# A change to a kernel

A Trainium2 kernel in raw Bass. Each change is traced through the code before it is run; then its result is given, and at the end why.

## The inputs

From the reference program:

~~~python
D_MODEL = 1024
BATCH = 1
SEQ = 512
DEPTH = 2
HEAD_DIM = 64
A_HEADS = 8
A_KV_HEADS = 2
B_HEADS = 8
B_KV_HEADS = 2
IDX_HEADS = 8
IDX_DIM = 64
WINDOW = 128
BLOCK = 128
TOPK_MAX = 256
ROPE_THETA = 10000.0
D_FF = ((-(-8 * D_MODEL // 3)) + 255) // 256 * 256
ALPHA = (2.0 * DEPTH) ** 0.25
BETA = (8.0 * DEPTH) ** -0.25
A_Q = A_HEADS * HEAD_DIM
A_KV = A_KV_HEADS * HEAD_DIM
B_Q = B_HEADS * HEAD_DIM
B_KV = B_KV_HEADS * HEAD_DIM
I_Q = IDX_HEADS * IDX_DIM
I_K = IDX_DIM
I_W = IDX_HEADS
_PIECES = [A_Q, A_KV, A_KV, B_Q, B_KV, B_KV, I_Q, I_K]
SPLITS = [int(v) for v in np.cumsum(_PIECES)]
D_IN = SPLITS[-1] + I_W
kernel_name = "hybrid_swa_sink_dsa_deepnorm_adaln"
_drawn_inputs = setup_inputs
def setup_inputs(seed: int = 0) -> dict:
    key = jax.random.key(seed)
    ks = jax.random.split(key, 20)
    f32 = jnp.float32
    nrm = lambda k, shape, s: jax.random.normal(k, shape, f32) * s
    x = nrm(ks[0], (BATCH, SEQ, D_MODEL), 1.0)
    c = nrm(ks[1], (BATCH, D_MODEL), 1.0)
    offset = jax.random.randint(ks[2], (BATCH, 1), 0, 1024, dtype=jnp.int32)
    positions = offset + jnp.arange(SEQ, dtype=jnp.int32)[None, :]
    w_ada = nrm(ks[3], (DEPTH, D_MODEL, 6 * D_MODEL), 0.5 * D_MODEL ** -0.5)
    b_ada = nrm(ks[4], (DEPTH, 6 * D_MODEL), 0.01)
    col_scale = np.ones((D_IN,), np.float32)
    col_scale[SPLITS[1]:SPLITS[2]] = BETA
    col_scale[SPLITS[4]:SPLITS[5]] = BETA
    w_in = nrm(ks[5], (DEPTH, D_MODEL, D_IN), D_MODEL ** -0.5) * jnp.asarray(col_scale)
    attn_sinks = nrm(ks[6], (DEPTH, A_HEADS), 1.0)
    g_a = 1.0 + nrm(ks[7], (DEPTH, A_Q), 0.02)
    g_b = 1.0 + nrm(ks[8], (DEPTH, B_Q), 0.02)
    w_o = nrm(ks[9], (DEPTH, A_Q + B_Q, D_MODEL), BETA * (A_Q + B_Q) ** -0.5)
    ln1_g = 1.0 + nrm(ks[10], (DEPTH, D_MODEL), 0.02)
    ln1_b = nrm(ks[11], (DEPTH, D_MODEL), 0.02)
    w_gate = nrm(ks[12], (DEPTH, D_MODEL, D_FF), D_MODEL ** -0.5)
    w_up = nrm(ks[13], (DEPTH, D_MODEL, D_FF), D_MODEL ** -0.5)
    w_down = nrm(ks[14], (DEPTH, D_FF, D_MODEL), BETA * D_FF ** -0.5)
    ln2_g = 1.0 + nrm(ks[15], (DEPTH, D_MODEL), 0.02)
    ln2_b = nrm(ks[16], (DEPTH, D_MODEL), 0.02)
    return {"x": x, "c": c, "positions": positions, "w_ada": w_ada, "b_ada": b_ada,
            "w_in": w_in, "attn_sinks": attn_sinks, "g_a": g_a, "g_b": g_b, "w_o": w_o,
            "ln1_g": ln1_g, "ln1_b": ln1_b, "w_gate": w_gate, "w_up": w_up, "w_down": w_down,
            "ln2_g": ln2_g, "ln2_b": ln2_b}
def setup_inputs(seed=0):
    import zlib
    import numpy as np
    out = dict(_drawn_inputs(seed))
    spreads = {}
    factors = {'attn_sinks': 4.013, 'g_a': 6.032, 'g_b': 5.72}
    for name, (base, spread) in spreads.items():
        noise = np.random.default_rng([zlib.crc32(name.encode()), seed]).standard_normal(out[name].shape)
        drawn = base * np.exp(spread * noise) if base else spread * noise
        out[name] = __import__('jax').numpy.asarray(drawn.astype(out[name].dtype))
    for name, factor in factors.items():
        out[name] = (out[name] * factor).astype(out[name].dtype)
    return out
~~~

## The kernel

This version passes the check below. Parts that the changes do not touch are left out, as marked.

~~~python
from contextlib import ExitStack
import numpy as np
import concourse.bass as bass
from concourse import mybir
F32 = mybir.dt.float32
F32R = mybir.dt.float32r
I32 = mybir.dt.int32
ALU = mybir.AluOpType
ACT = mybir.ActivationFunctionType
P = 128
D_MODEL, SEQ, DEPTH = 1024, 512, 2
HD = 64
HEADS = 8
KV_HEADS = 2
PAIRS = HEADS // KV_HEADS
TOPK = min(256, SEQ // 4)
# ... lines 17 to 20 left out
T = SEQ // P
KD = D_MODEL // P
# ... lines 23 to 25 left out
PW = 1024
CW = (512, 328, 512, 256, 512)
CK = (2, 2, 2, 4, 2)
CP = tuple(KD // k for k in CK)
C0P = tuple(sum(CP[:c]) for c in range(5))
WO_P = sum(CP)
GU_P = (WO_P + 8, WO_P + 8 + 2 * FG[0] + FG[0])
DN_P = (GU_P[0] + 2 * FG[0], GU_P[1] + 2 * FG[1])
NP = DN_P[1] + FG[1]
RING = 4
assert NP % RING == 0 and NP == 92 and D_MODEL == 1024 and SEQ == 512
PHASES = [(C0P[c], CP[c]) for c in range(5)] + [(WO_P, 4), (WO_P + 4, 4)]
# ... lines 38 to 40 left out
BANKS = {0: 0, 1: 4, 2: 0, 3: 0, WO0: 0, WO1: 4, DN00: 0, DN01: 4, DN10: 4, DN11: 0}
GU_BANK = (4, 0)
UNITS = [("A", t) for t in range(T)] + [("B", 0), ("B", 1), ("B", 3), ("B", 2)]
IDX_TILES = (3, 2, 1)
# ... lines 45 to 47 left out
P_RING = 4
QB_BANK = 5
QB_FREE = 40
PT_RING = 4
# ... lines 52 to 67 stand in the diff
CUT = -3.1e38
NEG = -1.0e38
# ... lines 70 to 73 left out
def build_trunk(nc, x, c_col, positions, inv_freq, weights, w_ada, b_ada, ln_col, ln_row, sinks, g_col, out):
    with ExitStack() as ctx:
        def sb(name, shape, dt=F32, on=ctx):
            return on.enter_context(nc.sbuf_tensor(name, shape, dt))
        def sem(name):
            return ctx.enter_context(nc.semaphore(name))
        bank = [ctx.enter_context(nc.psum_tensor(f"bank{i}", [P, 512], F32)) for i in range(8)]
        w_raw = sb("w_raw", [P, RING, PW])
        w_hi = sb("w_hi", [P, RING, PW], F32R)
        w_lo = sb("w_lo", [P, RING, PW], F32R)
        xs = sb("xs", [P, T, D_MODEL])
        hT_hi = sb("hT_hi", [P, KD, SEQ], F32R)
        hT_lo = sb("hT_lo", [P, KD, SEQ], F32R)
        scratch = sb("scratch", [P, PW])
        ada_w = sb("ada_w", [P, RING, PW])
        ada_acc = sb("ada_acc", [P, 2, PW])
        gt_row = sb("gt_row", [P, D_MODEL])
        g_row = sb("g_row", [P, D_MODEL])
        b_row = sb("b_row", [P, D_MODEL])
        ident = sb("ident", [P, P])
        ones = sb("ones", [P, P])
# ... lines 95 to 98 left out
        modb = sb("modb", [P, 6 * DEPTH, KD])
        mod = sb("mod", [P, 6 * DEPTH, KD])
# ... lines 101 to 116 left out
        with ExitStack() as att:
            pq = sb("pq", [P, 2, T, 512], on=att)
            pk = sb("pk", [P, T, 256], on=att)
            v_b = sb("v_b", [P, T, P + HD], on=att)
            v_a = sb("v_a", [P, T, P + HD], on=att)
            wi = sb("wi", [P, T, HEADS], on=att)
            qT = sb("qT", [P, 2, PAIRS, SEQ], on=att)
            kiT = sb("kiT", [P, SEQ], on=att)
# ... lines 125 to 131 stand in the diff
        with ExitStack() as ffn:
            gu_hi = sb("gu_hi", [P, FG[0], SEQ], F32R, on=ffn)
# ... lines 134 to 150 left out
        piece_used = sem("piece_used")
        tile_done = sem("tile_done")
# ... lines 153 to 158 left out
        proj_evac = sem("proj_evac")
# ... lines 160 to 162 left out
        roped = sem("roped")
        roped_dve = sem("roped_dve")
# ... lines 165 to 168 left out
        qk_transposed = sem("qk_transposed")
        qk_ready = sem("qk_ready")
        idx_scored = sem("idx_scored")
        relu_done = sem("relu_done")
        idx_acc = sem("idx_acc")
# ... lines 174 to 195 left out
        ada_used = sem("ada_used")
        mod_taken = sem("mod_taken")
        mod_reduced = sem("mod_reduced")
        gt_diag = sem("gt_diag")
        gt_spread = sem("gt_spread")
        gt_taken = sem("gt_taken")
# ... lines 202 to 212 left out
        def slot(l, p):
            return (l * NP + p) % RING
        def place(q, t):
            return WO0_ORDER.index(t) if q == WO0 else t
        def wait_phase(eng, l, q, t):
            if place(q, t) < T - 1:
                eng.wait_ge(tile_done, l * 33 + 3 * q + place(q, t) + 1)
            else:
                eng.wait_ge(piece_used, used(l, PHASES[q][0] + PHASES[q][1] - 1))
# ... lines 222 to 225 left out
        def at_tile(stage, t):
            return T * stage + t + 1
# ... lines 228 to 234 stand in the diff
            return 8 * l + u + 1
        def at_z(l, q, t):
            return 24 * l + 4 * (q - WO0) + t + 1
# ... lines 238 to 244 stand in the diff
            return bank[3 + n % 2] if n < QB_FREE else bank[(QB_BANK, 3, 4)[(n - QB_FREE) % 3]]
        def on_dve(u, h):
# ... lines 247 to 256 left out
            i = 8 * u + h - n
            return None if i < 0 else (i // 8, i % 8)
# ... lines 259 to 265 stand in the diff
            heads, (v, a, b) = rope_views(c, t)
            n = HD // 2
            def over_heads(table, d0, d1):
                return table[:, t, d0:d1].unsqueeze(1).to_broadcast([P, heads, d1 - d0])
            engine.tensor_tensor(b[:, :, 0:n], v[:, :, n:HD], over_heads(sin_t, 0, n), ALU.mult)
# ... lines 271 to 297 left out
        def _(pool):
            fetched = [2 * KD]
            def ada_fetch(upto):
                while fetched[0] < upto:
                    n = fetched[0]
                    if n >= RING:
                        pool.wait_ge(ada_used, n - RING + 1)
                    pool.dma_start(ada_w[:, n % RING, :], w_ada[n // KD, n % KD]).then_inc(ada_in[n % RING], 16)
                    fetched[0] += 1
# ... lines 307 to 311 left out
            def rope(l, c, t):
                pool.wait_ge(proj_evac, at_chunk(l, c, t))
                if at_roped(l, c, t) > 1:
                    pool.wait_ge(roped, at_roped(l, c, t) - 1)
                rotate(nc.gpsimd, c, t).then_inc(rotated, 1)
                pool.wait_ge(rotated, at_roped(l, c, t))
                rotate_sum(nc.gpsimd, c, t).then_inc(roped, 1)
# ... lines 319 to 350 left out
            nc.gpsimd.memset(ones[:], 1.0).then_inc(consts, 1)
# ... lines 352 to 358 left out
            for l in range(DEPTH):
# ... lines 360 to 362 left out
                for t in range(T):
                    rope(l, 0, t)
                    if l == 0:
                        ada_fetch(3 * KD + t + 1)
                pool.wait_ge(roped, at_roped(l, 0, T - 1))
                for g in range(KV_HEADS):
                    other = slice((1 - g) * HD, (2 - g) * HD)
# ... lines 370 to 380 stand in the diff
                        rsqrt(l, (i - LAG_ROOT) // 8)
                    if i in AFFINE_AT and l > 0:
                        affine(2 * l, AFFINE_AT.index(i))
                    if i in GAIN_AT:
                        gain(l, GAIN_AT.index(i))
# ... lines 386 to 403 left out
        def _(pe):
            nc.tensor.sem_inc(piece_used, RING)
            def wait_piece(l, p):
                pe.wait_ge(hi_ready, converted(l, p))
                pe.wait_ge(lo_ready, converted(l, p))
            def split_product(dst, a_hi, a_lo, b_hi, b_lo, first, last):
                pe.matmul(dst, a_hi, b_hi, start=first, stop=False)
                pe.matmul(dst, a_hi, b_lo, start=False, stop=False)
                return pe.matmul(dst, a_lo, b_hi, start=False, stop=last)
            def transpose_x(stage, t, b0):
# ... lines 414 to 420 left out
                    pe.wait_ge(h_scaled_act, at_tile(stage, t - 2))
                for k in range(KD):
# ... lines 423 to 434 stand in the diff
                pe.wait_ge(gt_diag, 2 * l + which + 1)
                for half in range(2):
                    m = pe.matmul(bank[b + half][:], ones[:], scratch[:, half * 512:(half + 1) * 512],
                                  start=True, stop=True)
                m.then_inc(gt_spread, 1)
            def accumulate(l, q, j0, j1, a_hi, a_lo, nk, width, wait_tile):
                p0, n = PHASES[q]
                for j in range(j0, j1):
                    wait_piece(l, p0 + j)
                    s = slot(l, p0 + j)
                    for t in range(T):
                        if j == 0:
                            wait_tile(t)
                        rows = slice(t * P, (t + 1) * P)
# ... lines 449 to 458 left out
            def finish_tile(l, q, t, a_hi, a_lo, wait_tile):
                p0, n = PHASES[q]
                rows = slice(t * P, (t + 1) * P)
# ... lines 462 to 476 left out
            def project_first(l):
                p0, n = PHASES[0]
                for pair in range(2):
                    for j in range(n):
# ... lines 481 to 483 left out
                        for t in (2 * pair, 2 * pair + 1):
# ... lines 485 to 488 left out
                            rows = slice(t * P, (t + 1) * P)
# ... lines 490 to 494 left out
                            if t == T - 1:
                                m.then_inc(piece_used, 1)
                            elif j == n - 1:
                                m.then_inc(tile_done, 1)
                        if pair == 0 and j == 1:
                            transpose_x(2 * l, T - 1, 4)
            def project(l, c, j0, j1):
                def wait_tile(t):
                    if c == 1:
                        pe.wait_ge(h_scaled_dve, scaled_dve(2 * l, T - 1))
                        pe.wait_ge(h_scaled_act, at_tile(2 * l, T - 1))
# ... lines 506 to 511 stand in the diff
                    pe.wait_ge(yT_hi, at_unit(l, n))
                    pe.wait_ge(yT_lo, at_unit(l, n))
                elif kind == "qb":
# ... lines 515 to 545 stand in the diff
                n = 8 * u + h
                if n < 2:
                    pe.wait_ge(qk_ready, at_chunk(l, 3, T - 1))
                    pe.wait_ge(proj_evac, at_chunk(l, 3, T - 1))
                else:
                    pe.wait_ge(masked, at_head(l, u, h) - (2 if n < QB_FREE else 3))
                if n == QB_FREE:
                    pe.wait_ge(proj_evac, at_chunk(l, 4, T - 1))
                if kind == "B" and h == 0:
                    pe.wait_ge(qk_ready, at_chunk(l, 4, t))
# ... lines 556 to 558 left out
                pe.matmul(s_bank(n)[:, 0:hi - lo], qT[:, a, h // 2, t * P:(t + 1) * P],
                          kT[:, a, h % 2, lo:hi], start=True, stop=True).then_inc(scored, 1)
# ... lines 561 to 568 stand in the diff
                for b in range((hi - lo) // P):
                    m = pe.transpose(bank[6 + h % 2][:, b * P:(b + 1) * P],
                                     prob[:, n % P_RING, b * P:(b + 1) * P], ident[:])
                m.then_inc(p_transposed, 1)
            def head_values(l, u, h):
# ... lines 574 to 576 left out
                if h == 0:
                    if u >= 2:
                        pe.wait_ge(y_ready, at_unit(l, u - 2))
                    else:
                        pe.wait_ge(proj_evac, at_chunk(l, 3, T - 1))
# ... lines 582 to 595 left out
            def project_qb(l, t, j):
                p = PHASES[4][0] + j
                if t == 0:
                    wait_piece(l, p)
                if j == 0 and t > 0:
                    pe.wait_ge(proj_evac, at_chunk(l, 4, t - 1))
                rows = slice(t * P, (t + 1) * P)
                s = slot(l, p)
                for kk in range(CK[4]):
                    k = j * CK[4] + kk
                    cols = slice(kk * CW[4], (kk + 1) * CW[4])
                    m = split_product(bank[QB_BANK][:], hT_hi[:, k, rows], hT_lo[:, k, rows],
                                      w_hi[:, s, cols], w_lo[:, s, cols], k == 0, k == KD - 1)
                if t == T - 1:
                    m.then_inc(piece_used, 1)
                elif j == CP[4] - 1:
                    m.then_inc(tile_done, 1)
            def out_first(l, t):
                p0, n = PHASES[WO0]
# ... lines 615 to 619 left out
                rows = slice(t * P, (t + 1) * P)
                for j in range(n):
# ... lines 622 to 629 left out
                    if t == WO0_ORDER[-1]:
                        m.then_inc(piece_used, 1)
                if t != WO0_ORDER[-1]:
                    m.then_inc(tile_done, 1)
            def attention(l):
                in_bank2 = ("chunk", 3)
                for i in range(64 + LAG_Y):
# ... lines 637 to 640 left out
                    if i in QB_STEPS:
                        project_qb(l, QB_STEPS.index(i) // CP[4], QB_STEPS.index(i) % CP[4])
                    if 0 <= i - LAG_V < 64:
                        head_values(l, (i - LAG_V) // 8, (i - LAG_V) % 8)
# ... lines 645 to 651 stand in the diff
                        in_bank2 = ("y", (i - LAG_Y) // 8)
            def gate_up(l, g):
                s0 = slot(l, GU_P[g])
# ... lines 655 to 694 left out
            def down(l, g, half):
                q = DN00 + 2 * g + half
                last = (g, half) == (1, 1)
                def wait_tile(t):
# ... lines 699 to 709 left out
                    elif q == DN10:
                        pe.wait_ge(z_done, at_z(l, DN01, t))
                        if t == T - 1:
                            pe.wait_ge(mod_taken, 6 * DEPTH)
# ... lines 714 to 718 left out
                if not last:
                    accumulate(l, q, 2 if q == DN00 else 0, PHASES[q][1], gu_hi, gu_lo, 2, 512, wait_tile)
                    return
                accumulate(l, q, 0, PHASES[q][1] - 4, gu_hi, gu_lo, 2, 512, wait_tile)
# ... lines 723 to 726 left out
            reduce_mod(0, 0)
            reduce_mod(1, 1)
            for t in range(T - 1):
                transpose_x(0, t, 4)
# ... lines 731 to 757 stand in the diff
                    if l == 0 and t == 3:
                        pe.wait_ge(mod_taken, 5)
                out_first(l, WO0_ORDER[2])
                pe.wait_ge(masked, at_head(l, 7, 7))
                wait_pT(pe, l, 7, 6)
                wait_pT(pe, l, 7, 7)
# ... lines 764 to 769 stand in the diff
                    if t == 0:
                        pe.wait_ge(z_done, at_z(l, WO0, T - 1))
# ... lines 772 to 780 left out
        def _(act):
            conv = [0]
            def convert(l, upto):
                while conv[0] < min(l * NP + upto, DEPTH * NP):
                    p = conv[0]
                    if WO_P <= p % NP < WO_P + 8:
                        act.wait_ge(weight_gained, 8 * l + p % NP - WO_P + 1)
                    else:
                        act.wait_ge(raw_in[p % RING], 16 * (p // RING + 1))
                    act.wait_ge(piece_used, p + 1)
                    nc.scalar.activation(w_hi[:, p % RING, :], w_raw[:, p % RING, :], ACT.Copy).then_inc(hi_ready, 1)
                    conv[0] += 1
            def build_h(stage, t, b0, upto):
# ... lines 794 to 812 left out
                nc.scalar.activation(hT_hi[:, :, t * P:(t + 1) * P],
                                     scratch[:].rearrange("p (k s) -> p k s", k=KD), ACT.Copy).then_inc(h_hi, 1)
            def evacuate(l, c, t):
# ... lines 816 to 826 stand in the diff
                    if l > 0:
                        act.wait_ge(qk_transposed, at_chunk(l - 1, 3, t))
                    for d in range(2):
                        nc.scalar.activation(pk[:, t, d * HD:(d + 1) * HD], src[:, 0:HD], ACT.Copy)
                    nc.scalar.activation(pk[:, t, P:2 * P], src[:, HD:HD + P], ACT.Copy)
                    nc.scalar.activation(v_b[:, t, 0:P], src[:, HD + P:HD + 2 * P], ACT.Copy)
                    nc.scalar.activation(v_b[:, t, P:P + HD], src[:, HD + P:2 * HD + P], ACT.Copy)
                    nc.scalar.activation(wi[:, t, :], src[:, HD + 2 * P:HD + 2 * P + HEADS], ACT.Copy,
                                         scale=HEADS ** -0.5 * HD ** -0.5).then_inc(proj_evac, 1)
                else:
                    act.wait_ge(qk_transposed, at_chunk(l, 1, t))
# ... lines 838 to 871 stand in the diff
                act.wait_ge(masked, at_head(l, u, h))
                p = prob[:, n % P_RING, 0:hi - lo]
                nc.scalar.activation(p, p, ACT.Exp, scale=-1.0, bias=nmax[:, u % 2, h:h + 1],
                                     accum_out=rowsum[:, u % 2, h:h + 1]).then_inc(probs, 1)
            def copy_p(l, u, h):
                lo, hi = keys_of(UNITS[u])
                act.wait_ge(p_transposed, at_head(l, u, h))
                if before := back(u, h, PT_RING):
                    act.wait_ge(av_done, at_head(l, *before))
# ... lines 881 to 895 left out
            def split_y(l, u):
# ... lines 897 to 899 left out
                nc.scalar.activation(hT_hi[:, k0:k0 + 4, t * P:(t + 1) * P],
                                     bank[2][:].rearrange("p (k s) -> p k s", k=4), ACT.Copy).then_inc(yT_hi, 1)
            def attention(l):
                for i in range(64 + LAG_SPLIT):
# ... lines 904 to 912 left out
                    if i - 1 in QB_STEPS[CP[4] - 1::CP[4]]:
                        evacuate(l, 4, QB_STEPS.index(i - 1) // CP[4])
                    for lag, part in ((LAG_NORM, square_y), (LAG_SCALE, scale_y), (LAG_SPLIT, split_y)):
# ... lines 916 to 922 stand in the diff
                p0 = GU_P[g]
                f0 = gu_before(l, g)
                s0 = slot(l, p0)
                with act.Fori(0, FG[g] // 2) as i:
                    for f in range(2):
                        act.wait_ge(piece_used, i * 4 + used(l, p0 + 2 * f))
                        nc.scalar.activation(silu_g[:, f, :], bank[GU_BANK[g] + 2 * f][:], ACT.Silu)\
                            .then_inc(gate_read, 1)
                        for j in (2 * f + 4, 2 * f + 5):
                            s = (s0 + j) % RING
                            act.wait_ge(raw_in[s], i * 16 + 16 * ((l * NP + p0 + j) // RING + 1))
                            act.wait_ge(piece_used, i * 4 + (l * NP + p0 + j + 1))
                            nc.scalar.activation(w_hi[:, s, :], w_raw[:, s, :], ACT.Copy).then_inc(hi_ready, 1)
# ... lines 936 to 942 left out
            for dst, src in ((modb[:], b_ada), (lnc[:], ln_col), (gcol[:], g_col)):
                act.dma_start(dst, src).then_inc(small_in, 16)
            act.dma_start(nsink[:], sinks.to_broadcast([P, DEPTH, HEADS])).then_inc(small_in, 16)
# ... lines 946 to 952 left out
            for l in range(DEPTH):
                for c in range(2):
# ... lines 955 to 980 stand in the diff
                for t in range(2):
                    build_h(2 * l + 1, t, 0, 0)
                convert(l, GU_P[0] + 3)
# ... lines 984 to 996 left out
        def _(dve):
# ... lines 998 to 1004 left out
            def convert(l, upto):
                while conv[0] < min(l * NP + upto, DEPTH * NP):
                    p = conv[0]
                    dve.wait_ge(hi_ready, p + 1)
                    if WO_P + 4 <= p % NP < WO_P + 8:
                        dve.wait_ge(weight_gained, 8 * l + p % NP - WO_P + 1)
                        dve.wait_ge(lo_ready, p)
                    nc.vector.tensor_tensor(w_lo[:, p % RING, :], w_raw[:, p % RING, :],
                                            w_hi[:, p % RING, :].bitcast(F32), ALU.subtract).then_inc(lo_ready, 1)
                    conv[0] += 1
            def ada_group(g, k0=0, k1=KD):
                for k in range(k0, k1):
                    n = g * KD + k
                    if k > 0:
                        dve.wait_ge(ada_used, n)
                    ada_piece(n, k, g)
            def ada_piece(n, k, g):
# ... lines 1022 to 1025 left out
                if k == 0:
                    if g >= 2:
                        dve.wait_ge(mod_reduced, g - 1)
                    nc.vector.tensor_scalar(ada_acc[:, g % 2, :], ada_w[:, n % RING, :], cc[:, 1, 0:1], None,
                                            ALU.mult).then_inc(ada_used, 1)
                else:
# ... lines 1032 to 1040 stand in the diff
                l, second = stage // 2, stage % 2
                sh, sc = mod[:, 6 * l + 3 * second, :], mod[:, 6 * l + 3 * second + 1, :]
                nc.vector.scalar_tensor_tensor(out=hcoef[:, stage, 0, :], in0=sc, scalar=1.0,
                                               in1=lnc[:, stage, 0, :], op0=ALU.add, op1=ALU.mult)
# ... lines 1045 to 1049 left out
            def gate_diagonal(l, which):
                g = 6 * l + (GT1, GT2)[which]
                if which == 0:
                    dve.wait_ge(roped, at_roped(l, 4, T - 1))
# ... lines 1054 to 1077 left out
            def split_h(stage, t):
                dve.wait_ge(h_hi, at_tile(stage, t))
                cols = slice(t * P, (t + 1) * P)
                nc.vector.tensor_tensor(hT_lo[:, :, cols], scratch[:].rearrange("p (k s) -> p k s", k=KD),
                                        hT_hi[:, :, cols].bitcast(F32), ALU.subtract).then_inc(h_lo, 1)
            def rope(l, c, t):
                dve.wait_ge(proj_evac, at_chunk(l, c, t))
                if at_roped(l, c, t) > 1:
                    dve.wait_ge(roped_dve, at_roped(l, c, t) - 1)
                step(rotate(nc.vector, c, t))
                rotate_sum(nc.vector, c, t).then_inc(roped_dve, 1)
            def add_index_head(l, i, h):
                t = IDX_TILES[i]
# ... lines 1091 to 1097 stand in the diff
                    nc.vector.tensor_scalar(sc, part, weight, None, ALU.mult).then_inc(idx_acc, 1)
                else:
                    nc.vector.scalar_tensor_tensor(out=sc, in0=part, scalar=weight, in1=sc, op0=ALU.mult, op1=ALU.add)\
                        .then_inc(idx_acc, 1)
                dve.wait_ge(idx_acc, n + 1)
                if h == HEADS - 1:
                    own = scores[:, SC_AT[t] + t * P:SC_AT[t] + w]
                    step(nc.vector.tensor_tensor(own, own, band[:, P:2 * P], ALU.add))
                    top_step[t] = steps[0]
# ... lines 1107 to 1119 left out
            def top_rounds(r0, r1):
                for r in range(r0, r1):
                    for t in IDX_TILES:
                        top_max(t)
                    for t in IDX_TILES:
                        top_replace(t)
# ... lines 1126 to 1188 left out
            def residual(l, q, t, first):
                half = (q - WO0) % 2
# ... lines 1191 to 1297 left out
            def attention(l):
                for i in range(64 + LAG_SPLIT):
# ... lines 1300 to 1313 left out
                            copy_p(l, u, h)
                    for lag, part in ((LAG_NORM, norm_y), (LAG_ROOT, ask_root), (LAG_SPLIT, split_y)):
# ... lines 1316 to 1322 stand in the diff
                f0 = gu_before(l, g)
                s0 = slot(l, p0)
                with_ada = (l, g) == (0, 0)
                def low_half(i, j):
                    s = (s0 + j) % RING
                    dve.wait_ge(hi_ready, i * 4 + converted(l, p0 + j))
# ... lines 1329 to 1383 left out
            for l in range(DEPTH):
# ... lines 1385 to 1390 left out
                if l == 0:
                    ada_group(3, 0, 2)
                convert(l, C0P[2] + 2)
                if l == 0:
# ... lines 1395 to 1423 stand in the diff
                convert(l, WO_P + 6)
                for t in WO0_ORDER[:2]:
                    residual(l, WO0, t, True)
                    convert(l, WO_P + 7 + WO0_ORDER.index(t))
# ... lines 1428 to 1435 stand in the diff
                last_tiles(l, WO1, 0)
                feed(l, 0)
# ... lines 1438 to 1482 left out
    for half in range(2):
        cols = slice(half * HALF, (half + 1) * HALF)
# ... lines 1485 to 1504 left out
def kernel(x, c, positions, w_ada, b_ada, w_in, attn_sinks, g_a, g_b, w_o,
# ... lines 1506 to 1515 left out
    rows = np.stack([np.stack([g, b]) for l in range(DEPTH)
                     for g, b in ((ln1_g[l], ln1_b[l]), (ln2_g[l], ln2_b[l]))])
    before = np.concatenate([np.stack([one, zero])[None], rows[:-1]])
# ... lines 1519 to 1541 left out
~~~

## The check

Each version is built for the chip and then run in the instruction-level simulator with its race detector on. The run must end, and the outputs must be finite and agree with the reference within bounds. A version can fail by a data race, a semaphore race, a deadlock, NaN or inf, wrong values, a read of memory that it has not written, or a refusal by the build. The simulator fills memory that was never written with NaN and refuses most reads of bytes that still belong to an earlier tile. The race detector takes semaphore waits and drains, with what follows from them, as order. Queue order serves between TensorE's matmuls and transposes, except in the row-tile case below; on another engine it does not order a compute instruction's write after an earlier compute instruction's read, whatever the distance. It also counts as data races, when nothing orders them, two engines on one PSUM bank and 32-partition quadrant, reads included; two matmuls from different row tiles of one tiling mode into one bank and quadrant; and two Pool instructions in which different Q7 cores both read or both write the same 16 partitions, the cores being counted from each operand's start partition. A wait on an engine's compute instruction covers its earlier compute instructions. Most reads of SBUF or PSUM bytes last written under another tensor's name are refused, padding included.

## Change 1, to the kernel above

~~~diff
--- before.py
+++ after.py
@@ -52,16 +52,18 @@
 DVE_HEADS = (3, 7)
 LAG_T, LAG_V = 3, 5
 LAG_NORM, LAG_ROOT, LAG_SCALE, LAG_Y, LAG_SPLIT = 6, 7, 8, 11, 12
-QB_STEPS = tuple(1 + 7 * n // 3 for n in range(T * CP[4]))
+QB_FRONT = 2
+QB_STEPS = (None,) * QB_FRONT + tuple(1 + 5 * n // 2 for n in range(T * CP[4] - QB_FRONT))
 ROPE_AT = tuple(QB_STEPS[CP[4] * t + CP[4] - 1] + 2 for t in range(T))
 QB_AT = tuple(r + 3 for r in ROPE_AT[:-1]) + (ROPE_AT[-1] + 7,)
-ASIDE_AT = tuple(range(42, 58, 2))
+ASIDE_AT = (12, 18, 24, 30, 42, 46, 50, 54, 64, 65, 66, 67)
+ASIDE_FROM = 3 * KD + 4
 WO_AT = (42, 47, 52, 57)
 GAIN_AT = (39, 44, 49, 54, 58, 60, 62, 64)
-AFFINE_AT = (0, 15, 23, 31)
-EARLY_ROUNDS = 3
-ROUND_TILES = {3 * n: (IDX_TILES if n < 6 else (3, 1)) for n in range(TOPK // 8 - EARLY_ROUNDS)}
-ROUND_TILES.update({41 + 2 * n: (2,) for n in range(TOPK // 8 - EARLY_ROUNDS - 6)})
+AFFINE_AT = (0, 8, 18, 28)
+EARLY_ROUNDS = 1
+ROUND_TILES = {5 * n // 2: (IDX_TILES if n < 4 else (3, 1)) for n in range(TOPK // 8 - EARLY_ROUNDS)}
+ROUND_TILES.update({42 + n: (2,) for n in range(TOPK // 8 - EARLY_ROUNDS - 4)})
 MASKS_AT = {37: (3, 1), 54: (2,)}
 SH1, SC1, GT1, SH2, SC2, GT2 = range(6)
 TAKEN = -3.3e38
@@ -125,7 +127,6 @@
             kT = sb("kT", [P, 2, KV_HEADS, SEQ], on=att)
             scores = sb("scores", [P, SC_W], on=att)
             pT = sb("pT", [P, PT_RING, 512], on=att)
-        rel = pq[:, 0]
         prob = pq[:, 1]
         y = gt_row[:].rearrange("p (b n) -> p b n", b=2)
         angles = pq[:, 1, 0:2]
@@ -228,7 +229,7 @@
         def at_chunk(l, c, t):
             return 20 * l + 4 * c + t + 1
         def at_roped(l, c, t):
-            return (8 * l + c + t + 1) if c in (0, 4) else (12 * l + 4 * (c - 1) + t + 1)
+            return (12 * l if c % 2 == 0 else 8 * l) + 4 * (c // 2) + t + 1
         def at_head(l, u, h):
             return 64 * l + 8 * u + h + 1
         def at_unit(l, u):
@@ -238,7 +239,9 @@
         def rs_index(l, r):
             return 16 * l + r
         def qk_bank(c, t):
-            return 2 if c == 4 else 4 + t
+            return {0: 4 + t, 2: (4, 6, 7, 4)[t], 4: 2}[c]
+        def index_bank(h):
+            return bank[4 + (h + 2) % 4]
         def gu_before(l, g):
             return l * FC + g * FG[0]
         def s_bank(n):
@@ -259,7 +262,7 @@
         def rope_views(c, t):
             heads = (8, 4, 8, 2, 8)[c]
             v = pk[:, t, 0:heads * HD] if c in (1, 3) else pq[:, (c // 2) % 2, t, :]
-            parts = scratch if c in (0, 4) else gt_row
+            parts = scratch if c % 2 == 0 else gt_row
             return heads, [a.rearrange("p (h d) -> p h d", h=heads)
                            for a in (v, parts[:, 0:heads * HD], parts[:, 512:512 + heads * HD])]
         def rotate(engine, c, t):
@@ -370,11 +373,13 @@
                     nc.gpsimd.memset(kT[other, :, g, :], 0.0).then_inc(keys_zeroed, 1)
                     pool.wait_ge(keys_zeroed, 2 * l + g + 1)
                 if l == 0:
-                    ada_fetch(4 * KD + RING)
+                    ada_fetch(ASIDE_FROM + RING)
                     pool.wait_ge(small_in, 16 * 6)
+                for t in range(T):
+                    rope(l, 2, t)
                 for i in range(64 + LAG_ROOT):
                     if i in ASIDE_AT and l == 0:
-                        ada_fetch(4 * KD + RING + ASIDE_AT.index(i) + 1)
+                        ada_fetch(ASIDE_FROM + RING + ASIDE_AT.index(i) + 1)
                     if i in ROPE_AT:
                         rope(l, 4, ROPE_AT.index(i))
                     if (i - LAG_ROOT) % 8 == 7 and i > LAG_ROOT:
@@ -423,12 +428,12 @@
                     m = pe.transpose(bank[b0 + 2 * (t % 2) + k // 4][:, (k % 4) * P:(k % 4 + 1) * P],
                                      xs[:, t, k * P:(k + 1) * P], ident[:])
                 m.then_inc(x_transposed, 1)
-            def reduce_mod(g, b):
+            def reduce_mod(g, b, c0=0):
                 if g == 0:
                     pe.wait_ge(consts, 4)
                 pe.wait_ge(ada_used, (g + 1) * KD)
                 for k in range(KD):
-                    m = pe.matmul(bank[b][:, k:k + 1], ada_acc[:, g % 2, k * P:(k + 1) * P], ones[:, 0:1],
+                    m = pe.matmul(bank[b][:, c0 + k:c0 + k + 1], ada_acc[:, g % 2, k * P:(k + 1) * P], ones[:, 0:1],
                                   start=True, stop=True)
                 m.then_inc(mod_reduced, 1)
             def spread_gate(l, which, b):
@@ -506,6 +511,40 @@
                     else:
                         pe.wait_ge(proj_evac, at_chunk(l, (None, None, 0, 2, 3)[c], t))
                 accumulate(l, c, j0, j1, hT_hi, hT_lo, CK[c], CW[c], wait_tile)
+            def finish_queries(l, t):
+                p0, n = PHASES[2]
+                rows = slice(t * P, (t + 1) * P)
+                for j in range(2, n):
+                    if t == 0:
+                        wait_piece(l, p0 + j)
+                    s = slot(l, p0 + j)
+                    for kk in range(CK[2]):
+                        k = j * CK[2] + kk
+                        cols = slice(kk * CW[2], (kk + 1) * CW[2])
+                        m = split_product(bank[BANKS[2] + t][:], hT_hi[:, k, rows], hT_lo[:, k, rows],
+                                          w_hi[:, s, cols], w_lo[:, s, cols], False, k == KD - 1)
+                    if t == T - 1:
+                        m.then_inc(piece_used, 1)
+                if t < T - 1:
+                    m.then_inc(tile_done, 1)
+            def project_keys(l, j, tiles):
+                p = PHASES[3][0] + j
+                s = slot(l, p)
+                for t in tiles:
+                    if t == 0:
+                        wait_piece(l, p)
+                    if j == 0:
+                        pe.wait_ge(proj_evac, at_chunk(l, 2, t))
+                    rows = slice(t * P, (t + 1) * P)
+                    for kk in range(CK[3]):
+                        k = j * CK[3] + kk
+                        cols = slice(kk * CW[3], (kk + 1) * CW[3])
+                        m = split_product(bank[BANKS[3] + t][:, 0:CW[3]], hT_hi[:, k, rows], hT_lo[:, k, rows],
+                                          w_hi[:, s, cols], w_lo[:, s, cols], k == 0, k == KD - 1)
+                    if t == T - 1:
+                        m.then_inc(piece_used, 1)
+                    elif j == CP[3] - 1:
+                        m.then_inc(tile_done, 1)
             def wait_bank2(l, before):
                 kind, n = before
                 if kind == "y":
@@ -515,31 +554,45 @@
                     pe.wait_ge(qk_ready, at_chunk(l, 4, n))
                 else:
                     pe.wait_ge(proj_evac, at_chunk(l, 3, T - 1))
-            def transpose_qk(l, c, t, before=None):
-                pe.wait_ge(roped if c in (0, 4) else roped_dve, at_roped(l, c, t))
+                    if l == 0:
+                        pe.wait_ge(mod_taken, 3)
+            def transpose_q(l, c, t, before=None):
+                pe.wait_ge(roped, at_roped(l, c, t))
                 if c == 0:
                     pe.wait_ge(proj_evac, at_chunk(l, 1, t))
                 elif c == 2:
-                    pe.wait_ge(relu_done, 24 * (l + 1))
-                elif c < 4:
-                    pe.wait_ge(qk_ready, at_chunk(l, c - 1, t))
+                    pe.wait_ge(idx_acc, 24 * (l + 1))
+                    if t == T - 1:
+                        pe.wait_ge(qk_ready, at_chunk(l, 2, 0))
                 else:
                     wait_bank2(l, before)
-                for j in range((4, 2, 4, 1, 4)[c]):
-                    src = pk[:, t, j * P:(j + 1) * P] if c in (1, 3) else pq[:, (c // 2) % 2, t, j * P:(j + 1) * P]
-                    m = pe.transpose(bank[qk_bank(c, t)][:, j * P:(j + 1) * P], src, ident[:])
+                for j in range(4):
+                    m = pe.transpose(bank[qk_bank(c, t)][:, j * P:(j + 1) * P],
+                                     pq[:, (c // 2) % 2, t, j * P:(j + 1) * P], ident[:])
                 m.then_inc(qk_transposed, 1)
-            def index_scores(l):
-                for i, t in enumerate(IDX_TILES):
-                    for h in range(HEADS):
-                        n = 24 * l + 8 * i + h
-                        if i == 0 and h < 4:
-                            pe.wait_ge(qk_ready, at_chunk(l, 1, T - 1))
-                        else:
-                            pe.wait_ge(relu_done, n - 3)
-                        g = 64 * (h % 2)
-                        pe.matmul(bank[4 + h % 4][:, 0:(t + 1) * P], qT[g:g + HD, 0, h // 2, t * P:(t + 1) * P],
-                                  kiT[g:g + HD, 0:(t + 1) * P], start=True, stop=True).then_inc(idx_scored, 1)
+            def transpose_keys(l, c, t):
+                pe.wait_ge(roped_dve, at_roped(l, c, t))
+                if t == 0:
+                    if c == 1:
+                        pe.wait_ge(qk_ready, at_chunk(l, 0, 1))
+                    else:
+                        pe.wait_ge(proj_evac, at_chunk(l, 3, 0))
+                for j, b in enumerate((4, 5) if c == 1 else (0,)):
+                    m = pe.transpose(bank[b][:, t * P:(t + 1) * P], pk[:, t, j * P:(j + 1) * P], ident[:])
+                m.then_inc(qk_transposed, 1)
+            def index_scores(l, i, h0, h1):
+                t = IDX_TILES[i]
+                for h in range(h0, h1):
+                    n = 24 * l + 8 * i + h
+                    if i == 0 and h < 3:
+                        pe.wait_ge(qk_ready, at_chunk(l, 1, 0))
+                    elif i == 0 and h == 3:
+                        pe.wait_ge(qk_ready, at_chunk(l, 1, T - 1))
+                    else:
+                        pe.wait_ge(idx_acc, n - 3)
+                    g = 64 * (h % 2)
+                    pe.matmul(index_bank(h)[:, 0:(t + 1) * P], qT[g:g + HD, 0, h // 2, t * P:(t + 1) * P],
+                              kiT[g:g + HD, 0:(t + 1) * P], start=True, stop=True).then_inc(idx_scored, 1)
             def head_scores(l, u, h):
                 kind, t = UNITS[u]
                 lo, hi = keys_of(UNITS[u])
@@ -561,8 +614,6 @@
             def transpose_p(l, u, h):
                 lo, hi = keys_of(UNITS[u])
                 pe.wait_ge(probs, at_head(l, u, h))
-                if l == 0 and (u, h) < (0, 2):
-                    pe.wait_ge(mod_taken, 4)
                 if before := back(u, h, 2):
                     wait_pT(pe, l, *before)
                 n = 8 * u + h
@@ -645,7 +696,7 @@
                     if i - 64 - LAG_V in (0, 1):
                         out_first(l, WO0_ORDER[i - 64 - LAG_V])
                     if i in QB_AT:
-                        transpose_qk(l, 4, QB_AT.index(i), in_bank2)
+                        transpose_q(l, 4, QB_AT.index(i), in_bank2)
                         in_bank2 = ("qb", QB_AT.index(i))
                     if (i - LAG_Y) % 8 == 7 and i > LAG_Y:
                         transpose_y(l, (i - LAG_Y) // 8, in_bank2)
@@ -731,27 +782,33 @@
             for l in range(DEPTH):
                 project_first(l)
                 project(l, 1, 0, 4)
-                project(l, 2, 0, 2)
-                for t in range(T):
-                    transpose_qk(l, 0, t)
-                for t in range(T):
-                    transpose_qk(l, 1, t)
-                index_scores(l)
-                project(l, 2, 2, 4)
-                project(l, 3, 0, 2)
-                for t in range(T):
-                    transpose_qk(l, 2, t)
-                for t in range(T):
-                    transpose_qk(l, 3, t)
+                project(l, 2, 0, 1)
+                for t in range(T):
+                    transpose_q(l, 0, t)
+                project(l, 2, 1, 2)
+                for t in range(T):
+                    transpose_keys(l, 1, t)
+                for t in range(T):
+                    index_scores(l, t // 2, 4 * (t % 2), 4 * (t % 2) + 4)
+                    finish_queries(l, t)
+                index_scores(l, 2, 0, 4)
+                project_keys(l, 0, (0, 1))
+                index_scores(l, 2, 4, 8)
+                project_keys(l, 0, (2, 3))
+                project_keys(l, 1, range(T))
+                for t in range(T):
+                    transpose_q(l, 2, t)
+                for j in range(QB_FRONT):
+                    project_qb(l, 0, j)
                 if l == 0:
-                    pe.wait_ge(qk_ready, at_chunk(l, 3, T - 1))
-                    reduce_mod(2, 6)
-                    reduce_mod(3, 7)
+                    pe.wait_ge(proj_evac, at_chunk(l, 3, 2))
+                    reduce_mod(2, 2)
+                for t in range(T):
+                    transpose_keys(l, 3, t)
                 attention(l)
                 def wait_wo1(t):
                     if t == 0:
                         pe.wait_ge(gt_taken, 2 * l + 1)
-                        pe.wait_ge(mod_taken, 4)
                         pe.wait_ge(masked, at_head(l, 7, 7))
                         wait_pT(pe, l, 7, 6)
                         wait_pT(pe, l, 7, 7)
@@ -764,6 +821,7 @@
                 spread_gate(l, 0, 5)
                 out_first(l, WO0_ORDER[3])
                 if l == 0:
+                    reduce_mod(3, 7, KD)
                     reduce_mod(4, 7)
                 for t in range(T):
                     finish_tile(l, WO1, t, hT_hi, hT_lo, wait_wo1)
@@ -816,11 +874,9 @@
                 wait_phase(act, l, c, t)
                 src = bank[QB_BANK if c == 4 else BANKS[c] + t]
                 if c in (0, 2, 4):
-                    if c == 4:
-                        act.wait_ge(idx_acc, 24 * (l + 1))
-                    elif l > 0 and c == 0:
+                    if l > 0 and c == 0:
                         act.wait_ge(qk_transposed, at_chunk(l - 1, 4, t))
-                    elif l > 0:
+                    elif l > 0 and c == 2:
                         act.wait_ge(p_transposed, 64 * l)
                     nc.scalar.activation(pq[:, (c // 2) % 2, t, :], src[:], ACT.Copy).then_inc(proj_evac, 1)
                 elif c == 1:
@@ -838,34 +894,25 @@
                     nc.scalar.activation(pk[:, t, 0:P], src[:, 0:P], ACT.Copy)
                     nc.scalar.activation(v_a[:, t, 0:P], src[:, P:2 * P], ACT.Copy)
                     nc.scalar.activation(v_a[:, t, P:P + HD], src[:, P:P + HD], ACT.Copy).then_inc(proj_evac, 1)
-            def copy_qk(l, c, t):
+            def copy_q(l, c, t):
                 act.wait_ge(qk_transposed, at_chunk(l, c, t))
                 if c == 4 and t == 0:
                     act.wait_ge(idx_scored, 24 * (l + 1))
-                n = (4, 2, 4, 1, 4)[c]
-                cols = slice(t * P, (t + 1) * P)
-                if c in (1, 3):
-                    src = bank[qk_bank(c, t)]
-                    if c == 1:
-                        nc.scalar.activation(kiT[:, cols], src[:, 0:P], ACT.Copy)
-                    for g in range(KV_HEADS):
-                        half = slice(g * HD, (g + 1) * HD)
-                        m = nc.scalar.activation(kT[half, c // 2, g, cols], src[half, (n - 1) * P:n * P], ACT.Copy)
-                    m.then_inc(qk_ready, 1)
-                    return
-                dst = qT[:, (c // 2) % 2, :, cols]
-                nc.scalar.activation(dst, bank[qk_bank(c, t)][:, 0:n * P].rearrange("p (j s) -> p j s", j=n), ACT.Copy)\
+                nc.scalar.activation(qT[:, (c // 2) % 2, :, t * P:(t + 1) * P],
+                                     bank[qk_bank(c, t)][:].rearrange("p (j s) -> p j s", j=4), ACT.Copy)\
                     .then_inc(qk_ready, 1)
+            def copy_keys(l, c):
+                act.wait_ge(qk_transposed, at_chunk(l, c, T - 1))
+                if c == 1:
+                    nc.scalar.activation(kiT[:], bank[4][:], ACT.Copy).then_inc(qk_ready, 1)
+                for g in range(KV_HEADS):
+                    half = slice(g * HD, (g + 1) * HD)
+                    nc.scalar.activation(kT[half, c // 2, g, :], bank[5 if c == 1 else 0][half, :], ACT.Copy)\
+                        .then_inc(qk_ready, 1 if (c, g) == (1, 0) else 2)
             def relu(l, i, h):
-                n = 24 * l + 8 * i + h
-                act.wait_ge(idx_scored, n + 1)
-                if 8 * i + h >= P_RING:
-                    act.wait_ge(idx_acc, n - P_RING + 1)
-                else:
-                    act.wait_ge(qk_transposed, at_chunk(l, 0, T - 1))
-                w = (IDX_TILES[i] + 1) * P
-                nc.scalar.activation(rel[:, (8 * i + h) % P_RING, 0:w], bank[4 + h % 4][:, 0:w], ACT.Relu)\
-                    .then_inc(relu_done, 1)
+                act.wait_ge(idx_scored, 24 * l + 8 * i + h + 1)
+                part = index_bank(h)[:, 0:(IDX_TILES[i] + 1) * P]
+                nc.scalar.activation(part, part, ACT.Relu).then_inc(relu_done, 1)
             def exponential(l, u, h):
                 lo, hi = keys_of(UNITS[u])
                 n = 8 * u + h
@@ -916,7 +963,7 @@
                         if (i - lag) % 8 == 7 and i > lag:
                             part(l, (i - lag) // 8)
                     if i in QB_AT:
-                        copy_qk(l, 4, QB_AT.index(i))
+                        copy_q(l, 4, QB_AT.index(i))
                     if i in WO_AT:
                         convert(l, WO_P + WO_AT.index(i) + 1)
             def feed(l, g):
@@ -955,26 +1002,25 @@
                     convert(l, C0P[c + 1] + 2)
                     for t in range(T):
                         evacuate(l, c, t)
-                    convert(l, C0P[c + 1] + 3)
-                for t in range(T):
-                    copy_qk(l, 0, t)
-                for t in range(T):
-                    copy_qk(l, 1, t)
-                for i in range(len(IDX_TILES)):
-                    for h in range(HEADS):
-                        relu(l, i, h)
-                convert(l, C0P[4] + 1)
-                for t in range(T):
-                    evacuate(l, 2, t)
-                convert(l, C0P[4] + 2)
+                    convert(l, C0P[c + 1] + 3 + c)
+                for t in range(T):
+                    copy_q(l, 0, t)
+                convert(l, C0P[3] + 1)
+                copy_keys(l, 1)
+                for n in range(6):
+                    for h in range(4):
+                        relu(l, n // 2, 4 * (n % 2) + h)
+                    if n == 0:
+                        convert(l, C0P[3] + 2)
+                    elif n <= T:
+                        evacuate(l, 2, n - 1)
+                convert(l, C0P[4] + 3)
                 for t in range(T):
                     evacuate(l, 3, t)
-                convert(l, C0P[4] + 3)
-                for t in range(T):
-                    copy_qk(l, 2, t)
-                for t in range(T):
-                    copy_qk(l, 3, t)
+                for t in range(T):
+                    copy_q(l, 2, t)
                 convert(l, C0P[4] + 4)
+                copy_keys(l, 3)
                 attention(l)
                 for t in range(T):
                     convert(l, WO_P + 4 + t + 1)
@@ -1032,9 +1078,9 @@
                     nc.vector.scalar_tensor_tensor(out=ada_acc[:, g % 2, :], in0=ada_w[:, n % RING, :],
                                                    scalar=cc[:, 1, k:k + 1], in1=ada_acc[:, g % 2, :],
                                                    op0=ALU.mult, op1=ALU.add).then_inc(ada_used, 1)
-            def take_mod(g, b):
+            def take_mod(g, b, c0=0):
                 dve.wait_ge(mod_reduced, g + 1)
-                nc.vector.tensor_tensor(mod[:, g, :], bank[b][:, 0:KD], modb[:, g, :], ALU.add)\
+                nc.vector.tensor_tensor(mod[:, g, :], bank[b][:, c0:c0 + KD], modb[:, g, :], ALU.add)\
                     .then_inc(mod_taken, 1)
                 dve.wait_ge(mod_taken, g + 1)
             def h_coefficients(stage):
@@ -1091,7 +1137,7 @@
                 w = (t + 1) * P
                 n = 24 * l + 8 * i + h
                 dve.wait_ge(relu_done, n + 1)
-                part = rel[:, (8 * i + h) % P_RING, 0:w]
+                part = index_bank(h)[:, 0:w]
                 sc = scores[:, SC_AT[t]:SC_AT[t] + w]
                 weight = wi[:, t, h:h + 1]
                 if h == 0:
@@ -1316,7 +1362,8 @@
                         if (i - lag) % 8 == 7 and i > lag:
                             part(l, (i - lag) // 8)
                     if i in ASIDE_AT and l == 0:
-                        ada_group(4, ASIDE_AT.index(i), ASIDE_AT.index(i) + 1)
+                        n = ASIDE_FROM + ASIDE_AT.index(i)
+                        ada_group(n // KD, n % KD, n % KD + 1)
                 conv[0] += 4
             def feed(l, g):
                 p0 = GU_P[g]
@@ -1395,29 +1442,20 @@
                     ada_group(3, 2, 4)
                 for t in range(T):
                     rope(l, 1, t)
-                convert(l, C0P[2] + 3)
-                for i in range(len(IDX_TILES)):
-                    for h in range(HEADS):
-                        add_index_head(l, i, h)
                 convert(l, C0P[3])
-                if l == 0:
-                    ada_group(3, 4, 6)
-                    convert(l, C0P[3] + 1)
-                    ada_group(3, 6, KD)
-                top_rounds(0, 1)
-                convert(l, C0P[3] + 1)
-                top_rounds(1, 2)
-                convert(l, C0P[4] + 1)
-                for t in range(T):
-                    rope(l, 2, t)
+                for n in range(6):
+                    for h in range(4):
+                        add_index_head(l, n // 2, 4 * (n % 2) + h)
+                    if n < 2:
+                        convert(l, C0P[3] + n + 1)
                 convert(l, C0P[4] + 2)
+                top_rounds(0, EARLY_ROUNDS)
+                convert(l, C0P[4] + 3)
                 for t in range(T):
                     rope(l, 3, t)
-                top_rounds(2, EARLY_ROUNDS)
                 convert(l, C0P[4] + 4)
                 if l == 0:
-                    take_mod(2, 6)
-                    take_mod(3, 7)
+                    take_mod(2, 2)
                 attention(l)
                 gate_diagonal(l, 0)
                 take_gate(l, 0, 5)
@@ -1428,8 +1466,9 @@
                 for t in WO0_ORDER[2:]:
                     residual(l, WO0, t, True)
                 if l == 0:
+                    dve.wait_ge(mod_reduced, 5)
+                    take_mod(3, 7, KD)
                     take_mod(4, 7)
-                if l == 0:
                     h_coefficients(1)
                 else:
                     h_coefficients(3)
~~~

### Trace

1. Hunks in order.
- Schedule: `QB_STEPS` gets two `None` in front, and `ROPE_AT`, `QB_AT`, `ASIDE_AT`, `AFFINE_AT`, `EARLY_ROUNDS` and `ROUND_TILES` follow.
- `rel` goes.
- `at_roped`, `qk_bank`, `index_bank` and `rope_views` renumber roped counts, banks 2, 4 to 7, and scratch/gt_row.
- Pool ropes chunk 2; ada fetch counts change.
- `reduce_mod` and `take_mod` get a column offset.
- PE gains `finish_queries`, `project_keys`, `transpose_q`, `transpose_keys` and split `index_scores`. The `mod_taken` waits in `transpose_p` and `wait_wo1` go.
- The PE main order changes; `reduce_mod(2)` uses bank 2, `reduce_mod(3)` bank 7 columns 8 to 15.
- ACT: `evacuate` loses the idx_acc wait; `copy_q`, `copy_keys` and in-place `relu` are new, and the order changes.
- DVE reads relu from PSUM; its order, ada pieces and `take_mod` places change.

2. Constants. CP=(4,4,4,2,4), so C0P=(0,4,8,12,14) and WO_P=18. `QB_STEPS` = None,None,1,3,6,8,11,13,16,18,21,23,26,28,31,33: 16 entries. ROPE_AT=(5,15,25,35), QB_AT=(8,18,28,42). `QB_STEPS.index(1)` is 2, thus tile 0, piece 2, and pieces 0 and 1 are issued before attention. No integer step equals None.

3. Top-k. TOPK=128 needs 16 rounds. Tiles 3 and 1: 1 early + 15 at 0,2,5,...,35 = 16, before the mask at 37. Tile 2: 1+4+11 (42 to 52) = 16, before 54. The keys do not collide. The bodies of the rounds are left out.

4. Roped counts. Pool: chunk 0 gives 12l+1..4, chunk 2 gives 5..8, chunk 4 gives 9..12, in the order in which Pool issues them. DVE: chunk 1 gives 8l+1..4, chunk 3 gives 5..8. `rotated` follows the Pool count. Scratch between ropes: `pool.wait_ge(roped, at_roped(l, c, t) - 1)` covers reuse, and `gate_diagonal` waits for 12l+12.

5. qk_ready. Chunk 0 gives 1..4. `copy_keys(l, 1)` adds 1, 1, 2, reaching 5, 6, 8. Chunk 2 gives 9..12, chunk 3 adds 2+2 to 16, chunk 4 ends at 20. The ACT issue order matches. Could an increment of 2 on an ACT instruction be refused? The Trainium skill's overview says compute semaphores step by 1, while the passing printed code shows a larger step only in `sem_inc(piece_used, RING)`, not on an ACTIVATE. This stays a small open risk; the arithmetic itself is consistent. qk_transposed gets four per chunk, in order 0,1,2,3,4.

6. Index banks. Heads 0..3 use 6, 7, 4, 5. Heads 0 to 2 wait qk_ready 20l+5: the bank 6 and 7 copies (counts 3, 4) and the kiT copy out of bank 4 (count 5) are complete. Head 3 waits 20l+8, after both kT copies out of bank 5. Head n≥4 waits `idx_acc, n - 3`, meaning head n-4 of the same bank has been added by DVE. For n=23 that is 20 heads, 0..19. In-place relu follows idx_scored, and DVE follows relu_done, so one engine holds a bank at a time. DVE reads one PSUM operand beside SBUF scores, within the one-PSUM-input rule; ACT writes fp32, also legal.

7. `transpose_keys(l,1)` writes banks 4 and 5; it waits qk_ready 20l+2, so the copies of tiles 0 and 1 are finished. `transpose_q(l,2)` uses 4,6,7,4 after idx_acc 24(l+1); tile 3 waits `at_chunk(l, 2, 0)` for the bank 4 copy. `transpose_keys(l,3)` uses bank 0 after chunk 3 tile 0 is evacuated.

8. Projections. `finish_queries` gives tile_done for t=0..2 and piece_used for pieces 10 and 11 at t=3; ACT's `wait_phase` asks exactly those. `project_keys` waits chunk 2's evacuation per tile before writing banks 0..3, gives piece_used at t=3 for pieces 12 and 13, and tile_done at j=1. `start` is set at k==0 only. `project_qb(l,0,0)` has no bank wait of its own: bank 5 was last read by DVE for head 7, and PE passed the idx_acc 24(l+1) wait in `transpose_q`. That closes it.

9. Weights ring. ACT converts up to piece 11 after chunk 1 (piece 11 needs piece 7 used). Piece 12 needs 8, used by `project(l, 2, 0, 1)`; piece 13 needs 9. Pieces 14..16 need 10, 11, 12; 12 is used in `project_keys(l, 0, (2, 3))`, after all relus and evacuations it needs. Piece 17 needs 13. DVE converts 12, 13 and 14 counts before its consumers and never waits for a hi that ACT issues behind a dependent of that lo. No cycle. The raw refill lines are left out.

10. PE/ACT/DVE interleave: PE issues index quarter, tile 0, quarter, tile 1, and so on; ACT does four relus, convert, four relus, evacuate tile 0. At n=4 ACT waits tile 3, which PE issues before `index_scores(l, 2, 0, 4)`. `index_scores(l, 2, 4, 8)` follows keys needing only evacuated tiles 0 and 1. It flows.

11. pq. Without `rel`, slot 0 is free after chunk 0's transposes, seen by ACT in `copy_q`; the chunk 4 write needs no idx_acc. Slot 1 (`prob`) is first written after heads scored, behind PE's chunk 2 transposes. For l=1 chunk 2 still waits p_transposed 64.

12. Attention banks. Heads 0 and 1 wait qk_ready 20l+16, covering bank 4, bank 0 (read by `copy_keys`) and banks 6 and 7, so the removed mod_taken wait has nothing left to guard. Bank 2: `reduce_mod(2, 2)` after chunk 3 tile 2 is evacuated; the first user waits mod_taken 3. At steps 18 and 42 a query transpose and a y transpose fall together: `in_bank2` becomes ("qb", 1) at 18 and ("qb", 3) at 42, then y waits qk_ready for that tile; ACT's `copy_q` in that step needs only earlier PE work and Pool's rope at 15 (35).

13. Ada. Pieces 28..39 in 12 steps complete groups 3 and 4. Pool fetches 32 before attention (needs ada_used 28, done before `rope(l, 1, t)`), then 33..44; each fetch waits DVE's piece of the same step, which DVE reaches without Pool's later work (rsqrt at 14, 22, 30 feeds DVE at 19, 27, 35). Step 67 is inside Pool's 71. Group 4 needs mod_reduced 3, given before attention. Group 5 then needs mod_reduced 4, given by the earlier `dve.wait_ge(mod_reduced, 5)`.

14. Bank 7: groups 3 and 4 write columns 8..15 and 0..7. Would DVE read during the second write? `dve.wait_ge(mod_reduced, 5)` precedes both reads. PE's wait for mod_taken 5 at t==3 protects the later output tile. mod[3] is first read in `h_coefficients(1)`, afterwards.

15. Weighing. No printed line gives a race, cycle or wrong count. The riskiest new access is the in-place relu in banks 4..7, closed by `pe.wait_ge(idx_acc, n - 3)`. Remaining doubt lies in left-out lines and the step of 2. The forecast is a pass.

Verdict before the run: it passes the check (chance of passing: 80 in 100).

### Result

The version passed the check. It also gave the right result on a Trainium2 chip.

## Why change 1 passed

A near version failed with a data race:

~~~text
PsumBankConflict: PSUM bank conflict (core 0): PE WRITE(bank6) and the earlier DVE READ(bank6) both use PSUM bank 6, partitions 0-31, and nothing orders them: the earlier instruction is DVE instruction #442 and engine PE is only synchronized with DVE instructions through #440.
Prior Instruction I-8872 : DVE TensorCopy out=[dt.float32@gt_row_set+512:[[1024, 128], [1, 512]]] in=[dt.float32@bank6_set:[[512, 128], [1, 512]]]  update:S[gt_taken]++1
[cut]
~~~

From that version to this one:

~~~diff
--- before.py
+++ after.py
@@ -429,10 +429,10 @@
                                      xs[:, t, k * P:(k + 1) * P], ident[:])
                 m.then_inc(x_transposed, 1)
-            def reduce_mod(g, b):
+            def reduce_mod(g, b, c0=0):
                 if g == 0:
                     pe.wait_ge(consts, 4)
                 pe.wait_ge(ada_used, (g + 1) * KD)
                 for k in range(KD):
-                    m = pe.matmul(bank[b][:, k:k + 1], ada_acc[:, g % 2, k * P:(k + 1) * P], ones[:, 0:1],
+                    m = pe.matmul(bank[b][:, c0 + k:c0 + k + 1], ada_acc[:, g % 2, k * P:(k + 1) * P], ones[:, 0:1],
                                   start=True, stop=True)
                 m.then_inc(mod_reduced, 1)
@@ -813,6 +813,6 @@
                         wait_pT(pe, l, 7, 6)
                         wait_pT(pe, l, 7, 7)
-                    if l == 0 and t >= 2:
-                        pe.wait_ge(mod_taken, t + 2)
+                    if l == 0 and t == 3:
+                        pe.wait_ge(mod_taken, 5)
                 out_first(l, WO0_ORDER[2])
                 pe.wait_ge(masked, at_head(l, 7, 7))
@@ -822,5 +822,5 @@
                 out_first(l, WO0_ORDER[3])
                 if l == 0:
-                    reduce_mod(3, 6)
+                    reduce_mod(3, 7, KD)
                     reduce_mod(4, 7)
                 for t in range(T):
@@ -1079,7 +1079,7 @@
                                                    scalar=cc[:, 1, k:k + 1], in1=ada_acc[:, g % 2, :],
                                                    op0=ALU.mult, op1=ALU.add).then_inc(ada_used, 1)
-            def take_mod(g, b):
+            def take_mod(g, b, c0=0):
                 dve.wait_ge(mod_reduced, g + 1)
-                nc.vector.tensor_tensor(mod[:, g, :], bank[b][:, 0:KD], modb[:, g, :], ALU.add)\
+                nc.vector.tensor_tensor(mod[:, g, :], bank[b][:, c0:c0 + KD], modb[:, g, :], ALU.add)\
                     .then_inc(mod_taken, 1)
                 dve.wait_ge(mod_taken, g + 1)
@@ -1467,5 +1467,6 @@
                     residual(l, WO0, t, True)
                 if l == 0:
-                    take_mod(3, 6)
+                    dve.wait_ge(mod_reduced, 5)
+                    take_mod(3, 7, KD)
                     take_mod(4, 7)
                     h_coefficients(1)
~~~

The easiest place to break is the adaLN reduction of group 3, now issued after `spread_gate(l, 0, 5)`. That call fills `bank[b + half]`, banks 5 and 6, and DVE then copies both out in `take_gate`. PE's wait for those copies, `pe.wait_ge(gt_taken, 2 * l + 1)`, comes only inside `wait_wo1`, after the reductions.

The near version issued `reduce_mod(3, 6)` there. Its message names PE's write of bank6 against the DVE TensorCopy that carries the `gt_taken` increment, with PE synchronized only through DVE instruction #440 while the copy is #442. The rule, no two engines on one PSUM bank and quadrant without order, is in the message and in the PSUM page.

`reduce_mod(3, 7, KD)` uses bank 7, which the gate spread does not touch. Its last attention readers are covered by the printed `wait_pT(pe, l, 7, 7)`. Groups 3 and 4 then share the bank in columns 8 to 15 and 0 to 7, so disjoint columns alone would leave DVE's first read against PE's second group. `dve.wait_ge(mod_reduced, 5)` closes that, and `pe.wait_ge(mod_taken, 5)` guards the output tile in bank 7. Removing only the DVE wait is not run.

The trace in hindsight. The forecast was right. Step 14 decided the bank 7 sharing with `dve.wait_ge(mod_reduced, 5)`. It did not test the reductions against the gate copies of banks 5 and 6, the hazard that the near version met; step 15 called the in-place relu the riskiest access instead.

Step 5 is false in "shows a larger step only in `sem_inc(piece_used, RING)`": printed DMAs also use `.then_inc(small_in, 16)`. The pass settles step 5's doubt about an ACTIVATE that increments by 2: the build accepted it and the chip gave the right result. Steps 3 and 9 rest partly on left-out lines, as the trace says.

To carry over. When a small PSUM reduction moves behind another use of the banks, list the last reader of the chosen bank on every engine and check that the writer's wait for it stands before the write, not in a later helper. When two results share a bank, make the reader wait for both writes even if the columns are disjoint.
